# A change to a kernel

A Trainium2 kernel in Tile for eight cores. Each change is traced through the code before it is run; then its result is given, and at the end why.

## The inputs

From the reference program:

~~~python
D_MODEL = 2048
BATCH = 1
SEQ = 256
DEPTH = 1
CHUNK = 64
N_HEADS_M = 4
HEAD_DIM_M = 256
D_M = N_HEADS_M * HEAD_DIM_M
N_HEADS_SB = 8
HEAD_DIM_SB = 128
D_SB = N_HEADS_SB * HEAD_DIM_SB
CONV_W = 4
D_FF = 5632
D_PLE = 256
Q_BLOCK = 128
ALPHA = (2.0 * DEPTH) ** 0.25
BETA = (8.0 * DEPTH) ** -0.25
LN_EPS = 1e-5
NEG_BIG = -1e30
F_BIAS_LO = 3.0
F_BIAS_HI = 6.0
IN_COLS = 4 * D_M + 2 * N_HEADS_M + 3 * D_SB + 2 * D_MODEL
kernel_name = "hybrid_mlstm_stickbreaking_macaron_deepnorm"
_drawn_inputs = setup_float32
def setup_float32(seed: int = 0) -> dict:
    key = jax.random.key(0)
    ks = jax.random.split(key, 24)
    f32 = jnp.float32
    def nrm(k, shape, scale):
        return jax.random.normal(k, shape, f32) * scale
    col_scale = jnp.concatenate([
        jnp.ones((2 * D_M,), f32), jnp.full((D_M,), BETA, f32),
        jnp.ones((D_M + 2 * N_HEADS_M + 2 * D_SB,), f32), jnp.full((D_SB,), BETA, f32),
        jnp.ones((2 * D_MODEL,), f32)])
    f_bias = jnp.linspace(F_BIAS_LO, F_BIAS_HI, N_HEADS_M, dtype=f32)
    b_gates_m = jnp.concatenate([nrm(ks[5], (DEPTH, N_HEADS_M), 0.1),
                                 f_bias[None, :] + nrm(ks[6], (DEPTH, N_HEADS_M), 0.1)], axis=-1)
    return {
        "x": nrm(ks[0], (BATCH, SEQ, D_MODEL), 1.0),
        "p": nrm(ks[1], (DEPTH, BATCH, SEQ, D_PLE), 1.0),
        "ffn1_w1": nrm(ks[2], (DEPTH, D_MODEL, D_FF), D_MODEL ** -0.5),
        "ffn1_w3": nrm(ks[3], (DEPTH, D_MODEL, D_FF), D_MODEL ** -0.5),
        "ffn1_w2": nrm(ks[4], (DEPTH, D_FF, D_MODEL), BETA * D_FF ** -0.5),
        "ln1_g": 1.0 + nrm(ks[7], (DEPTH, D_MODEL), 0.02),
        "ln1_b": nrm(ks[8], (DEPTH, D_MODEL), 0.02),
        "w_in": nrm(ks[9], (DEPTH, D_MODEL, IN_COLS), D_MODEL ** -0.5) * col_scale,
        "b_gates_m": b_gates_m,
        "conv_m": nrm(ks[10], (DEPTH, CONV_W, 2 * D_M), CONV_W ** -0.5),
        "norm_m": 1.0 + nrm(ks[11], (DEPTH, D_M), 0.02),
        "w_up_m": nrm(ks[12], (DEPTH, D_M, D_MODEL), BETA * D_M ** -0.5),
        "w_up_sb": nrm(ks[13], (DEPTH, D_SB, D_MODEL), BETA * D_SB ** -0.5),
        "w_out": nrm(ks[14], (DEPTH, D_MODEL, D_MODEL), BETA * D_MODEL ** -0.5),
        "ln2_g": 1.0 + nrm(ks[15], (DEPTH, D_MODEL), 0.02),
        "ln2_b": nrm(ks[16], (DEPTH, D_MODEL), 0.02),
        "ffn2_w1": nrm(ks[17], (DEPTH, D_MODEL, D_FF), D_MODEL ** -0.5),
        "ffn2_w3": nrm(ks[18], (DEPTH, D_MODEL, D_FF), D_MODEL ** -0.5),
        "ffn2_w2": nrm(ks[19], (DEPTH, D_FF, D_MODEL), BETA * D_FF ** -0.5),
        "ln3_g": 1.0 + nrm(ks[20], (DEPTH, D_MODEL), 0.02),
        "ln3_b": nrm(ks[21], (DEPTH, D_MODEL), 0.02),
        "w_ple_gate": nrm(ks[22], (DEPTH, D_MODEL, D_MODEL), D_MODEL ** -0.5),
        "w_ple_proj": nrm(ks[23], (DEPTH, D_PLE, D_MODEL), D_PLE ** -0.5),
    }
def setup_float32(seed=0):
    import zlib
    import numpy as np
    out = dict(_drawn_inputs(seed))
    spreads = {}
    factors = {'ln1_g': 3.088,
     'ln1_b': 2.885,
     'norm_m': 8.0,
     'ln2_g': 3.022,
     'ln2_b': 3.196,
     'ln3_g': 3.201,
     'ln3_b': 3.073}
    for name, (base, spread) in spreads.items():
        noise = np.random.default_rng([zlib.crc32(name.encode()), seed]).standard_normal(out[name].shape)
        drawn = base * np.exp(spread * noise) if base else spread * noise
        out[name] = jnp.asarray(drawn.astype(out[name].dtype))
    for name, factor in factors.items():
        out[name] = (out[name] * factor).astype(out[name].dtype)
    return out
def setup_inputs():
    return {k: jnp.asarray(v).astype(jnp.bfloat16) for k, v in setup_float32(0).items()}
~~~

## The kernel

This version passes the check below. Parts that the changes do not touch are left out, as marked.

~~~python
from concourse import mybir
import concourse.bass as bass
from concourse.masks import make_identity
from concourse.replica_groups import get_cc_xor_peer_info
BF = mybir.dt.bfloat16
F32 = mybir.dt.float32
ACT = mybir.ActivationFunctionType
ALU = mybir.AluOpType
AX = mybir.AxisListType
ALPHA = 2.0 ** 0.25
EPS = 1e-5
VSUM = ((1, 1), (2, 1), (3, 0))
MERGE = ((1, 1), (2, 1))
ALL = ("core_a", "core_b", "hbm")
GROUPS = [list(range(8))]
def input_shard_spec():
    col = (None, None, ALL)
    row = (None, ALL, None)
    quad = (None, ("core_a", "core_b"), None)
    return {
        "ffn1_w1": col, "ffn1_w3": col, "ffn1_w2": quad,
        "ffn2_w1": col, "ffn2_w3": col, "ffn2_w2": quad,
        "w_up_m": col, "w_up_sb": col, "w_out": row,
        "w_ple_gate": col, "w_ple_proj": col,
    }
def kernel(tc, ins, outs):
    from contextlib import ExitStack
    with ExitStack() as es:
        _body(tc, ins, outs, es)
class Task:
    def __init__(self, gen, prio, r):
        self.gen, self.prio, self.r, self.req = gen, prio, r, None
class Sched:
    GAP = 0.15
    def __init__(self):
        self.ev, self.free, self.pool = {}, {}, {}
        self.tasks, self.end, self.cur, self.gate = [], 0.0, None, {}
    def fire(self, name, dt=0.0):
        self.ev[name] = self.end + dt
    def add_pool(self, kind, items):
        self.pool[kind] = [(0.0, it) for it in items]
    def get(self, kind):
        self.pool[kind].sort(key=lambda x: x[0])
        return self.pool[kind].pop(0)[1]
    def rel(self, kind, it):
        self.pool[kind].append((self.end, it))
    def spawn(self, gen, dt=0.2, prio=None):
        t = Task(gen, self.cur.prio if prio is None else prio, self.end + dt)
        self.tasks.append(t)
        self.advance(t, init=True)
# ... lines 51 to 75 left out
        for kind, n in needs.items():
# ... lines 77 to 106 left out
def _st(eng, dur, r=None, **needs):
    return (eng, dur, needs, r)
def _ev(*names):
    return ("ev", names)
def _body(tc, ins, outs, es):
    nc = tc.nc
    pid = nc.partition_id()
    ds = bass.ds
    V, S, G, T = nc.vector, nc.scalar, nc.gpsimd, nc.tensor
    ET = mybir.EngineType
    sch = Sched()
# ... lines 118 to 123 left out
    big = [xp.tile([128, 2, 8, 128], BF, name=f"big{h}") for h in range(2)]
    qb = [xp.tile([128, 2, 4, 128], BF, name=f"qb{h}") for h in range(2)]
    ydb = [xp.tile([128, 8, 256], BF, name=f"ydb{h}") for h in range(2)]
    xgb = [xp.tile([128, 2, 8, 128], BF, name=f"xgb{h}") for h in range(2)]
    hj1 = xp.tile([128, 256], BF, name="hj1")
    hj2 = [xp.tile([128, 128], BF, name=f"hj2{h}") for h in range(2)]
# ... lines 130 to 133 left out
    WINDOW = [8.0]
# ... lines 135 to 148 left out
    def a2a(dst, src):
        return exchange(dst, src, 1.46, rearrange="R p S f -> S p R f")
    def ag(dst, src, us=1.46, more=False):
        return exchange(dst, src, us, more, repeat="R p f -> S p R f")
    PB = "PE"
    sch.add_pool("ps", list(range(8)))
    sch.add_pool("f", list(range(8)))
    sch.add_pool("b", list(range(6)))
    def swap(mine, theirs, buf):
        sem = cc.sems[semi[0]]
        semi[0] += 1
        for arm in tc.SwitchCoreId([ET.Pool], n=128):
            peer = get_cc_xor_peer_info(arm.logical, 1, node_id_4=arm.node_id_4)
            cc.remote_dma(theirs(arm.logical % 2), mine(arm.logical % 2), remote_sem=sem, pid=peer.peer_pid,
                          routing_id=peer.peer_routing_id, dma_engine_mask=peer.peer_dma_mask)
        cc.wait_inc(sem, 16, acquire=[buf])
        start = min(max(clk[0], sch.end + 0.8), sch.end + 0.8 + 0.5 * WINDOW[0])
        clk[0] = max(clk[0], start) + 0.4
        return start + 0.8
    def psum(dt=F32):
        i = sch.get("ps")
        t = pp.tile([128, 512] if dt == F32 else [128, 1024], dt, tag=f"ps{i}", name=f"ps{i}")
        return i, t
    def ft(shape=(128, 256)):
        i = sch.get("f")
        return i, tp.tile(list(shape), F32, tag=f"f{i}", name=f"ft{i}", bufs=1)
    def bt_(shape=(128, 256)):
        i = sch.get("b")
        return i, tp.tile(list(shape), BF, tag=f"b{i}", name=f"bt{i}", bufs=1)
    def cpy(eng, out, in_):
        if eng is S:
            return S.copy(out, in_)
        return eng.tensor_copy(out, in_)
    S.preload_act_table_set("natural_log_exp_and_others")
    inflight = []
    def ld(name):
        sch.ev[name] = clk[0] + 1.55
    pending_gate = [None]
    def sync_after(i, p):
        tc.add_manual_dep(i.ins, p.ins.name, mybir.DependencyInfo(
            mybir.DependencyClass.Sync, mybir.DependencyReason.DATA), reason="bounded queue")
    def dma(out, in_, us):
        i = nc.sync.dma_start(out=out, in_=in_)
        clk[0] = max(clk[0], sch.end + 1.25) + 0.985 * us
        if pending_gate[0] is not None:
            for g in pending_gate[0].split():
                sync_after(i, sch.gate[g])
            pending_gate[0] = None
        tot = us
        for j, (p, d) in enumerate(reversed(inflight)):
            tot += d
            if tot > WINDOW[0] and j >= 2:
                sync_after(i, p)
                break
        inflight.append((i, us))
        return i
    x = ins["x"][0]
    xr = x.rearrange("(h p) d -> p h d", p=128)
    xin = wp.tile([128, 2, 2048], BF, tag="wu", name="xin")
    class FFN:
        pass
    def alloc_ffn(n):
        f = FFN()
        ta, tc_ = ("wA", "wC") if n == 1 else ("wC", "wA")
        f.a = wp.tile([128, 16, 704], BF, tag=ta, name="w1t")
        f.b = wp.tile([128, 16, 704], BF, tag="wB", name="w3t")
        f.c = wp.tile([128, 6, 2048], BF, tag=tc_, name="w2t") if n == 1 else None
        f.tl = wp.tile([128, 16, 128], BF, tag="wtl", name="wtl")
        f.w1 = ins[f"ffn{n}_w1"][0].rearrange("(k p) f -> p k f", p=128)
        f.w3 = ins[f"ffn{n}_w3"][0].rearrange("(k p) f -> p k f", p=128)
        f.w2 = ins[f"ffn{n}_w2"][0]
        return f
    def send_hj(buf, name, needs):
        yield _ev(needs)
        yield _st("G", 0.1)
        sch.ev[name] = swap(lambda a: buf[0:64, :], lambda a: buf[64:128, :], buf[:])
        sch.fire("sent_" + name)
    def load_g1(f, k, n=2):
        for k0 in range(k, k + 2, n):
            dma(f.a[:, k0:k0 + n, 0:384], f.w1[:, k0:k0 + n, 0:384], 0.3 * n)
            dma(f.b[:, k0:k0 + n, 0:384], f.w3[:, k0:k0 + n, 0:384], 0.3 * n)
            if n == 1:
                ld(f"ldk{k0}")
    def load_g2(f, k):
        dma(f.a[:, k:k + 4, 384:704], f.w1[:, k:k + 4, 384:704], 1.0)
        dma(f.b[:, k:k + 4, 384:704], f.w3[:, k:k + 4, 384:704], 1.0)
    def load_w2(f, n):
        w2r = f.w2.rearrange("(a j) d -> a j d", a=2)
        mine = w2r[ds(par, 1), 0:640].rearrange("a (k p) d -> p (a k) d", p=128)
        own, other = 256 * par, 256 - 256 * par
        for i, a in enumerate((par, 1 - par)):
            tl = w2r[ds(a, 1), 640:704].rearrange("a p (q c) -> p (a q) c", q=4)
            dma(f.c[64 * i:64 * i + 64, 5, 0:1024].rearrange("p (q c) -> p q c", q=4), tl[:, :, ds(own, 256)], 0.4)
        for q in range(4):
            for i, off in enumerate((other, own)):
                o = 512 * q + 256 * (1 - i)
                dma(f.c[:, 0:5, o:o + 256], mine[:, :, ds(off + 512 * q, 256)], 1.0)
            ld(f"w2{n}{q}")
    par, hd = pid % 2, pid // 2
    f1 = alloc_ffn(1)
    for c in range(8):
        dma(xin[:, :, 256 * c:256 * c + 256], xr[:, :, 256 * c:256 * c + 256], 0.4)
        ld(f"ldx{c}")
        load_g1(f1, 2 * c, 2 if c else 1)
        ld(f"ldg{c}")
    for k in range(0, 16, 4):
        load_g2(f1, k)
        ld(f"ldh{k // 4}")
    ld("g21")
    load_w2(f1, 1)
    zw = cp.tile([128, 512], BF, name="zw")
    V.memset(zw[:], 0.0)
    zb = zw[:, 0:128]
    ident = cp.tile([128, 128], BF, name="ident")
    make_identity(nc, ident[:])
    identh = cp.tile([128, 128], BF, name="identh")
    V.tensor_scalar_mul(identh[:], ident[:], 0.5)
    def const(shape, val, name, dt=F32):
        t = cp.tile(shape, dt, name=name)
        V.memset(t[:], val)
        return t
    def tri(src, name, dt, fill, base, cf, cm):
        t = cp.tile([128, 128], dt, name=name)
        G.affine_select(out=t[:], in_=src[:], compare_op=ALU.is_ge, fill=fill, base=base,
                        pattern=[[cf, 128]], channel_multiplier=cm)
        return t
    ones_n = const([128, 128], 1.0 / 2048.0, "ones_n")
    epsc = const([128, 1], EPS, "epsc")
# ... lines 277 to 285 left out
    strict = tri(onef, "strict", F32, 0.0, -1, 1, -1)
    base = par * 1024 + hd * 256
    prow = cp.tile([128, 128], BF, name="prow")
    V.memset(prow[:], 0.0)
    pin = ap_.tile([128, 2, 256], BF, name="pin")
    bg = cp.tile([1, 8], BF, name="bg")
    def load_params():
        q = G
        for i, nm in enumerate(("ln1_g", "ln1_b", "ln2_g", "ln2_b", "ln3_g", "ln3_b")):
            q.dma_start(out=prow[16 * i:16 * i + 16, :], in_=ins[nm][0].rearrange("(m p) -> m p", p=128))
        q.dma_start(out=prow[96:97, :], in_=ins["norm_m"][0:1, ds(pid * 128, 128)])
        for c in range(2):
            q.dma_start(out=prow[97 + 4 * c:101 + 4 * c, :], in_=ins["conv_m"][0][:, ds(base + 128 * c, 128)])
        q.dma_start(out=bg[:], in_=ins["b_gates_m"][0:1, :])
    load_params()
    sch.ev["params"] = 16.0
    bgd = cp.tile([1, 2], F32, name="bgd")
    pcol = cp.tile([128, 128], F32, name="pcol")
# ... lines 304 to 306 left out
    diag = cp.tile([128, 8, 128], BF, name="diag")
    pT = ap_.tile([128, 2, 256], BF, name="pT")
    xT = wp.tile([128, 16, 256], BF, tag="wo", name="xT")
    hT = ap_.tile([128, 5, 256], BF, name="hT")
    res = [ap_.tile([128, 16, 16], F32, name=f"res{h}") for h in range(2)]
    def setup_params():
# ... lines 313 to 319 left out
        yield _st("V", 0.15)
        V.tensor_copy(bgd[:, 0:1], bg[:, ds(hd, 1)])
        V.tensor_copy(bgd[:, 1:2], bg[:, ds(hd + 4, 1)])
        sch.spawn(diags())
    def p_transpose():
        yield _ev("sent_a2A", "pin")
        yield _st("P", 0.3, ps=1)
        ip, pst = psum(BF)
        for h in range(2):
            for kk in range(2):
                T.transpose(pst[:, kk * 256 + h * 128:kk * 256 + h * 128 + 128],
                            pin[:, h, kk * 128:kk * 128 + 128], ident[:])
        yield _st("S", 0.5)
        S.copy(pT[:].rearrange("p k t -> p (k t)"), pst[:, 0:512])
        sch.rel("ps", ip)
        sch.fire("pT", 0.2)
    def diags():
        for i in range(8):
            yield _st("G", 0.58)
            G.tensor_scalar_mul(diag[:, i, :], ident[:], pcol[:, 97 + i:98 + i])
        sch.fire("diag")
    def first_res():
        yield _ev("xT7")
        for h in range(2):
            yield _st("V", 0.2)
            V.tensor_scalar_mul(res[h][:], xT[:, :, ds(pid * 16 + 128 * h, 16)], ALPHA)
        sch.fire("res0")
    srcs = [None, None]
    def evac(out, in_, name):
        e = "S" if sch.free.get("S", 0) <= sch.free.get("V", 0) else "V"
        yield _st(e, 0.33)
        sch.gate["a" + name[1:]] = cpy(S if e == "S" else V, out, in_)
        sch.fire(name)
    def y_partial(h, q, n, passes):
        if q == 0:
            srcs[h] = xp.tile([128, 2, 8, 128], BF, tag=f"src{h}", name=f"src{h}")
        sv = srcs[h][:, q // 2].rearrange("p s (m t) -> p m s t", t=16)
        for hf in range(2):
# ... lines 358 to 365 left out
            def ev_(hf=hf, ip=ip, ps=ps):
                yield from evac(sv[:, 4 * (q % 2) + 2 * hf:4 * (q % 2) + 2 * hf + 2],
                                ps[:, 0:256].rearrange("p (m s t) -> p m s t", m=2, s=8),
                                f"y{n}{'AB'[h]}{2 * q + hf}")
                sch.rel("ps", ip)
            sch.spawn(ev_())
    def chain(h, idn, n):
        li = n - 1
        c = "AB"[h]
        arr = []
        for z_ in range(2):
            yield _ev(*[f"y{n}{c}{4 * z_ + i}" for i in range(4)])
            yield _st("G", 0.1)
            arr.append(exchange(big[h][:, z_], srcs[h][:, z_], 0.73, rearrange="R p S f -> S p R f"))
            sch.fire(f"sent_a{n}{c}{z_}")
        sch.fire(f"sent_a{n}{c}")
# ... lines 382 to 385 left out
        st = tp.tile([128, 64], F32, tag="st", name="st")
# ... lines 387 to 442 left out
        var = tp.tile([128, 32], F32, tag="var", name="var")
# ... lines 444 to 475 left out
    def send_x(h, n, z_, src, ib):
        c = "AB"[h]
        if (n, h, z_) == (1, 1, 0):
            yield _ev("sent_qk0")
        yield _st("G", 0.1)
        one = (n, h) in MERGE
        t = ag(xgb[h][:, z_], src, 0.73, more=one and z_ == 0)
        if z_:
            sch.rel("b", ib)
            sch.ev[f"x{n}{c}"] = t - (0.0 if one else 0.4)
            sch.fire(f"sent_x{n}{c}")
    def next_res(h, li, z3, iz, lb):
        yield _st("V", 0.34)
        V.tensor_tensor(res[h][:], z3, lb(), ALU.add)
        sch.rel("f", iz)
        yield _st("V", 0.34)
        V.tensor_scalar_mul(res[h][:], res[h][:], ALPHA)
        sch.fire(f"res{li + 1}{'AB'[h]}")
    def xgv(h, k):
        return xgb[h][:, k // 8, :, 16 * (k % 8):16 * (k % 8) + 16]
    def sigmoid(e, in_, n):
        d = 0.07 + n * 0.00104
        yield _st("V", d)
        V.tensor_scalar(e, in_, -1.0, 80.0, ALU.mult, ALU.min)
        yield _st("S", d)
        S.activation(e, e, ACT.Exp)
        yield _st("S", d)
        S.activation(e, e, ACT.Ln, bias=1.0)
        yield _st("S", d)
        S.activation(e, e, ACT.Exp, scale=-1.0)
    def silu_mul(out, p1, p3, np_, n, banks, name):
        d = 0.07 + n * 0.00104
        yield _st("V", 0.0, f=1)
        ie, ef = ft()
        e = ef[0:np_, 0:n]
        yield from sigmoid(e, p1, n)
        yield _st("V", d)
        V.tensor_tensor(e, p1, e, ALU.mult)
        yield _st("V", d)
        V.tensor_tensor(out, e, p3, ALU.mult)
        sch.rel("f", ie)
        for b in banks:
            sch.rel("ps", b)
        sch.fire(name)
    def up_tile(f, n, h, rhs, j):
        t0 = 128 * h
        nm = f"h{n}{'AB'[h]}{j}"
        yield _st("P", 1.06 if n == 1 or j == 5 else 0.53, ps=1)
        ip, ps = psum()
        if j == 5:
            for k in range(16):
                T.matmul(ps[:, 0:128], lhsT=f.tl[:, k, :], rhs=rhs(k), start=(k == 0), stop=(k == 15))
            sch.spawn(silu_mul(hj2[h][0:64, :], ps[0:64, 0:128], ps[64:128, 0:128], 64, 128, [ip], nm))
            return
        for i, w in enumerate((f.a, f.b)):
            if i == 1:
                yield _st("P", 1.06 if n == 1 else 0.53, r=0.0)
            for k in range(16):
                if k == 8 and n == 2:
                    yield _st("P", 0.53, r=0.0)
                T.matmul(ps[:, 128 * i:128 * i + 128], lhsT=w[:, k, 128 * j:128 * j + 128], rhs=rhs(k),
                         start=(k == 0), stop=(k == 15))
        sch.spawn(silu_mul(hT[:, j, t0:t0 + 128], ps[:, 0:128], ps[:, 128:256], 128, 128, [ip], nm))
    def w2out(f, n, h):
        c = "AB"[h]
        t0 = 128 * h
        yield _ev(*[f"h{n}{c}{j}" for j in range(5)], *(["y1A7"] if n == 1 and h else []))
        w, ci = f().c, 1 if n == 1 else 3
        hj = hj1[:, t0:t0 + 128] if n == 1 else hj2[h][:]
        srcs[h] = xp.tile([128, 2, 8, 128], BF, tag=f"src{h}", name=f"src{h}")
        for z_ in range(2):
            sv = srcs[h][:, z_].rearrange("p s (m t) -> p m s t", t=16)
            yield _ev(f"w2{n}{2 * z_}", f"w2{n}{2 * z_ + 1}")
            for i in range(4):
                q, joint = 2 * z_ + i % 2, i // 2
                if joint:
                    yield _ev(f"hj1" if n == 1 else f"hj2{h}")
                yield _st("P", 2 * (5 + joint) * 0.067, ps=1)
                ip, ps = psum()
                for mm in range(2):
                    o = ps[:, mm * 128:mm * 128 + 128]
                    c0 = 512 * q + 256 * (1 - joint) + 128 * mm
                    for k in range(5):
                        T.matmul(o, lhsT=w[:, k, c0:c0 + 128], rhs=hT[:, k, t0:t0 + 128], start=(k == 0),
                                 stop=(k == 4 and not joint))
                    if joint:
                        c0 = 256 * q + 128 * mm
                        T.matmul(o, lhsT=w[:, 5, c0:c0 + 128], rhs=hj, start=False, stop=True)
                def ev_(i=i, ip=ip, ps=ps, sv=sv, z_=z_, joint=joint):
                    m0 = 4 * (i % 2) + (2 * par if joint else 2 - 2 * par)
                    yield from evac(sv[:, ds(m0, 2)], ps[:, 0:256].rearrange("p (m s t) -> p m s t", m=2, s=8),
                                    f"y{ci}{c}{4 * z_ + i}")
                    sch.rel("ps", ip)
                sch.spawn(ev_())
        if h == 1:
            sch.fire("ffn1_done" if n == 1 else "w2B")
    def tails(f, n):
        yield _ev(f"g2{n}")
        for i, w in enumerate((f().a, f().b)):
            yield _st("V", 0.6)
            V.tensor_copy(f().tl[:, :, 64 * i:64 * i + 64], w[:, :, 640:704])
        sch.fire(f"tl{n}")
    def ffn1_g1():
        a, b = f1.a, f1.b
        bk = []
        def xcp(e, c, pst, half, ip, last):
            o = xT[:, 2 * c:2 * c + 2, :].rearrange("p k t -> p (k t)")
            yield _st(e, 0.3)
            cpy(V if e == "V" else S, o[:, 256 * half:256 * half + 256], pst[:, 256 * half:256 * half + 256])
            sch.fire(f"xT{c}{half}")
            if half == 1:
                sch.fire(f"xT{c}")
            if last:
                sch.rel("ps", ip)
        def xpose(c):
            yield _ev(f"ldx{c}")
            for kk in range(2):
                if kk == 0 or c == 0:
                    yield _st("P", 0.22 if c < 3 else 0.26, ps=1)
                    ip, pst = psum(BF)
                for h in range(2):
                    T.transpose(pst[:, kk * 256 + h * 128:kk * 256 + h * 128 + 128],
                                xin[:, h, (2 * c + kk) * 128:(2 * c + kk) * 128 + 128], ident[:])
                if c == 0:
                    sch.spawn(xcp("VS"[kk], c, pst, kk, ip, True))
            if c:
                sch.spawn(xcp("V", c, pst, 0, ip, False))
                sch.spawn(xcp("S", c, pst, 1, ip, True))
        def acc(k, js=range(3)):
            for j in js:
                for i, w in enumerate((a, b)):
                    T.matmul(bk[j][1][:, 256 * i:256 * i + 256], lhsT=w[:, k, 128 * j:128 * j + 128], rhs=xT[:, k, :],
                             start=False, stop=(k == 15 and i == 1))
        for j in range(3):
            yield _st("P", 0.27, ps=1)
            bk.append(psum())
            T.matmul(bk[j][1][:, 0:512], lhsT=zb, rhs=zw[:], start=True, stop=False)
        yield from xpose(0)
        for c in range(8):
            if c == 0:
                yield _ev("ldk0", "xT00")
                yield _st("P", 0.7)
                acc(0)
                yield from xpose(1)
                yield _ev("ldk1", "xT0")
                yield _st("P", 0.65)
                acc(1)
                continue
            if c < 7:
                yield from xpose(c + 1)
            yield _ev(f"ldg{c}", f"xT{c}", f"xT{c}0")
            if c == 7:
                break
            yield _st("P", (1.3, 1.53, 1.57)[min(c, 3) - 1])
            for k in (2 * c, 2 * c + 1):
                acc(k)
        def nm(j):
            yield from silu_mul(hT[:, j, :], bk[j][1][:, 0:256], bk[j][1][:, 256:512], 128, 256,
                                [bk[j][0]], f"h1A{j}")
            sch.fire(f"h1B{j}")
        for j in range(3):
            yield _st("P", 0.53)
            for k in (14, 15):
                acc(k, (j,))
            sch.spawn(nm(j))
        sch.fire("g1_done")
    def ffn1_g2(kind):
        yield _ev("g1_done")
        banks = []
        for g in range(4):
            ks = range(4 * g, 4 * g + 4)
            if kind == 5:
                yield _ev(f"tl1{g}")
                yield _st("P", 0.53, ps=0 if g else 1)
                if g == 0:
                    banks = [psum()]
                for k in ks:
                    T.matmul(banks[0][1][:, 0:256], lhsT=f1.tl[:, k, :], rhs=xT[:, k, :], start=(k == 0), stop=(k == 15))
                continue
            n = 256 if kind == 3 else 128
            yield _ev(f"ldh{g}")
            yield _st("P", 1.06 if kind == 3 else 0.53, ps=0 if g else 2)
            if g == 0:
                banks = [psum() for _ in range(2)]
            for k in ks:
                for i, w in enumerate((f1.a, f1.b)):
                    T.matmul(banks[i][1][:, 0:n], lhsT=w[:, k, 128 * kind:128 * kind + 128], rhs=xT[:, k, 0:n],
                             start=(k == 0), stop=(k == 15))
        def act():
            ids = [b[0] for b in banks]
            if kind == 5:
                pb = banks[0][1]
                yield from silu_mul(hj1[0:64, :], pb[0:64, 0:256], pb[64:128, 0:256], 64, 256, ids, "h1J")
                return
            yield from silu_mul(hT[:, kind, 0:n], banks[0][1][:, 0:n], banks[1][1][:, 0:n], 128, n, ids, f"h1A{kind}")
            if kind == 3:
                sch.fire("h1B3")
        sch.spawn(act())
        sch.fire(f"up_a{kind}")
    def tails1():
        for g in range(4):
            yield _ev(f"ldh{g}")
            for i, w in enumerate((f1.a, f1.b)):
                yield _st("V", 0.2)
                V.tensor_copy(f1.tl[:, 4 * g:4 * g + 4, 64 * i:64 * i + 64], w[:, 4 * g:4 * g + 4, 640:704])
            sch.fire(f"tl1{g}")
        sch.fire("mid")
    def ffn1_rest():
        xb = lambda k: xT[:, k, 128:256]
        yield _ev("up_a3", "up_a4", "up_a5")
        yield from up_tile(f1, 1, 1, xb, 4)
        sch.fire("up_done")
    w_in = ins["w_in"][0].rearrange("(k p) f -> p k f", p=128)
    wif8 = wp.tile([128, 16, 8], BF, name="wif8")
    wif = wp.tile([128, 16, 33], BF, name="wif")
    ws = wp.tile([128, 2, 16, 256], BF, tag="ws", name="ws")
    wsb = wp.tile([128, 3, 16, 128], BF, name="wsb")
    dma(wif8[:], w_in[:, :, 4096:4104], 0.9)
    ld("wif8")
    def ws_load(i, k):
        dma(ws[:, i, k:k + 4], w_in[:, k:k + 4, ds(base + 2048 * i, 256)], 0.8)
        if k == 12:
            ld(f"ws{i}")
    for k in (0, 4):
        ws_load(0, k)
    W = FFN()
    W.f2 = None
    def gated(name, gate):
        yield _ev("sent_" + name)
        pending_gate[0] = gate
        WINDOW[0] = 4.5
    def loads2():
        def wsb_load(i):
            off = (4104, 5128, 6152)[i]
            for k in range(0, 16, 4):
                dma(wsb[:, i, k:k + 4], w_in[:, k:k + 4, ds(pid * 128 + off, 128)], 0.73)
        def wg_load(i, ks):
            off = (7176, 9224)[i]
            for k in ks:
                dma(W.wg[:, i, k:k + 4], w_in[:, k:k + 4, ds(pid * 256 + off, 256)], 0.8)
            ld(f"wg{i}")
        yield _ev("up_done", "sent_a1A0")
        pending_gate[0] = "a1A3"
        WINDOW[0] = 4.5
        for k in (8, 12):
            ws_load(0, k)
        yield from gated("a1A", "a1A7")
        for k in range(0, 16, 4):
            ws_load(1, k)
        W.wg = wp.tile([128, 2, 16, 256], BF, tag="wA", name="wg")
        wg_load(0, range(0, 8, 4))
        yield from gated("x1A", "x1A")
        wg_load(0, range(8, 16, 4))
        wsb_load(0)
# ... lines 730 to 735 left out
        W.wu = wp.tile([128, 2, 8, 256], BF, tag="wu", name="wu")
# ... lines 737 to 741 left out
        W.wpp = wp.tile([128, 2, 256], BF, name="wpp")
# ... lines 743 to 746 left out
        W.wo = wp.tile([128, 2, 2048], BF, tag="wo", name="wo")
# ... lines 748 to 767 left out
        W.wpg = wp.tile([128, 16, 256], BF, tag="ws", name="wpg")
# ... lines 769 to 773 left out
        W.f2.c = wp.tile([128, 6, 2048], BF, tag="wA", name="w2t2")
        load_w2(W.f2, 2)
    pre = ap_.tile([128, 2, 260], BF, name="pre")
    carry = ap_.tile([1, 2], F32, name="carry")
    ucol = ap_.tile([128, 2], F32, name="ucol")
    vfull = ap_.tile([128, 2, 2, 128], BF, name="vfull")
    svt = ap_.tile([128, 2, 128], BF, name="svt")
    skT = ap_.tile([128, 256], BF, name="skT")
    sqT = [ap_.tile([128, 128], BF, name=f"sqT{h}") for h in range(2)]
    og = ap_.tile([128, 2, 128], F32, name="og")
    sg = [ap_.tile([128, 2, 256], F32, name=f"sg{h}") for h in range(2)]
    ysrc = [xp.tile([128, 2, 128], BF, name=f"ys{h}") for h in range(2)]
    def setup_mixer():
        yield _ev("mid")
        yield _st("V", 0.5)
        V.memset(wif[:], 0.0)
        V.memset(pre[:, :, 0:4], 0.0)
        yield _ev("wif8")
        yield _st("V", 0.2)
        V.tensor_copy(wif[:, :, 0:1], wif8[:, :, ds(hd, 1)])
        V.tensor_copy(wif[:, :, 32:33], wif8[:, :, ds(hd + 4, 1)])
        sch.fire("wif")
    def proj(h, w, ps):
        for k in range(16):
            T.matmul(ps, lhsT=w(k), rhs=xgv(h, k), start=(k == 0), stop=(k == 15))
    def conv_pre(h, ip, ps):
        t0 = 128 * h
        yield _st("V", 0.34)
        V.tensor_copy(pre[:, :, 4 + t0:4 + t0 + 128], ps[:, 0:256].rearrange("p (i t) -> p i t", i=2))
        sch.rel("ps", ip)
        sch.fire(f"pre{h}")
# ... lines 805 to 817 left out
    def vo_copy(h, ip, ps):
        yield _st("S", 0.3)
        S.copy(qb[h][:, ds(par, 1), 2:4, :].rearrange("p z a b -> p (z a b)"), ps[:, 0:256])
        sch.rel("ps", ip)
        sch.fire(f"vo{h}")
    def front_q(h):
        t0 = 128 * h
        yield _ev(f"x1{'AB'[h]}", "ws0")
        for i in range(2):
            yield _st("P", 1.06, ps=1 if i == 0 else 0)
            if i == 0:
                ip, ps = psum()
            proj(h, lambda k: ws[:, 0, k, 128 * i:128 * i + 128], ps[:, 128 * i:128 * i + 128])
        sch.spawn(conv_pre(h, ip, ps))
        yield _ev("ws1")
        yield _st("P", 1.06, ps=1)
        iv, pv = psum()
        proj(h, lambda k: ws[:, 1, k, 0:128], pv[:, 0:128])
        yield _ev(f"pre{h}", "diag")
        yield _st("P", 0.55, ps=1)
        ip, ps2 = psum()
        for i in range(2):
            for j in range(4):
                T.matmul(ps2[:, 128 * i:128 * i + 128], lhsT=diag[:, 4 * i + j, :],
                         rhs=pre[:, i, t0 + 1 + j:t0 + 1 + j + 128], start=(j == 0), stop=(j == 3))
        sch.spawn(conv_silu(h, ip, ps2))
        yield _st("P", 1.06)
        proj(h, lambda k: ws[:, 1, k, 128:256], pv[:, 128:256])
        sch.spawn(vo_copy(h, iv, pv))
        if h == 1:
            sch.fire("ws_done")
    def front_g(h):
        yield _ev(f"x1{'AB'[h]}", "wif")
        yield _st("P", 1.06, ps=1)
        ip, ps = psum()
        proj(h, lambda k: wif[:, k, :], ps[0:33, 0:128])
        sch.spawn(gates_if(h, ip, ps))
    def gates_if(h, ip, ps):
        g4 = tp.tile([1, 6, 128], F32, tag="g4", name="g4", bufs=1)
# ... lines 857 to 906 left out
    def front_sb(h):
        t0 = 128 * h
        yield _ev(f"x1{'AB'[h]}", "wsbqk")
        for i in range(2):
            yield _st("P", 1.06, ps=1 if i == 0 else 0)
            if i == 0:
                ip, ps = psum()
            proj(h, lambda k: wsb[:, i, k, :], ps[:, 128 * i:128 * i + 128])
        def cps():
            yield _st("S", 0.2)
            S.mul(sqT[h][:], ps[:, 0:128], 128.0 ** -0.5)
            yield _st("V", 0.2)
            V.tensor_copy(skT[:, t0:t0 + 128], ps[:, 128:256])
            sch.rel("ps", ip)
            sch.fire(f"sqk{h}")
        sch.spawn(cps())
        yield _ev("wsb")
        yield _st("P", 1.06, ps=1)
        iv, pv = psum()
        proj(h, lambda k: wsb[:, 2, k, :], pv[:, 0:128])
        def cpv():
            yield _st("S", 0.2, b=1)
            ib, vT = bt_()
            S.copy(vT[:, 0:128], pv[:, 0:128])
            sch.rel("ps", iv)
            yield _st("P", 0.07, ps=1)
            it, pst = psum(BF)
            T.transpose(pst[:, 0:128], vT[:, 0:128], ident[:])
            sch.rel("b", ib)
            yield _st("S", 0.2)
            S.copy(svt[:, h, :], pst[:, 0:128])
            sch.rel("ps", it)
            sch.fire(f"sv{h}")
        sch.spawn(cpv())
    def sb_attn(h):
        yield _ev(f"sqk{h}")
        n = h + 1
        w = 128 * n
        d = 0.07 + w * 0.00104
        yield _st("P", 0.07 * n, ps=1)
        ip, ps = psum()
        for s_ in range(n):
            T.matmul(ps[:, 128 * s_:128 * s_ + 128], lhsT=skT[:, 128 * s_:128 * s_ + 128], rhs=sqT[h][:], start=True, stop=True)
        yield _st("S", d, f=2)
        i1, t1 = ft()
        i2, sp = ft()
        S.activation(t1[:, 0:w], ps[:, 0:w], ACT.Abs)
        yield _st("S", d)
        S.activation(t1[:, 0:w], t1[:, 0:w], ACT.Exp, scale=-1.0)
        yield _st("S", d)
        S.activation(t1[:, 0:w], t1[:, 0:w], ACT.Ln, bias=1.0)
        yield _st("V", d)
        V.scalar_tensor_tensor(sp[:, 0:w], ps[:, 0:w], 0.0, t1[:, 0:w], ALU.max, ALU.add)
        sch.rel("ps", ip)
        sch.rel("f", i1)
        dg = slice(128 * h, 128 * h + 128)
        yield _st("V", 0.2)
        V.tensor_tensor(sp[:, dg], sp[:, dg], strict[:], ALU.mult)
        yield _st("P", 0.4 + 0.7 * h, ps=1)
        ip, pe = psum()
        for s_ in range(n):
            o = pe[:, 128 * s_:128 * s_ + 128]
            T.matmul(o, lhsT=skT[:, 128 * s_:128 * s_ + 128], rhs=sqT[h][:], start=True, stop=False)
            if s_ == h:
                T.matmul(o, lhsT=ident[:], rhs=negm[:], start=False, stop=False)
            for s2 in range(s_ + 1, n):
                T.matmul(o, lhsT=negones[:], rhs=sp[:, 128 * s2:128 * s2 + 128], start=False, stop=False)
            T.matmul(o, lhsT=ntri[:], rhs=sp[:, 128 * s_:128 * s_ + 128], start=False, stop=True)
        sch.rel("f", i2)
        yield _st("S", d, b=1)
        ib, att = bt_()
        S.activation(att[:, 0:w], pe[:, 0:w], ACT.Exp)
        sch.rel("ps", ip)
        sch.fire(f"att{h}")
        yield _ev(f"att{h}", f"sv{h}")
        yield _st("P", 0.15, ps=1)
        ip, py = psum()
        for s_ in range(n):
            T.matmul(py[:, 0:128], lhsT=svt[:, s_, :], rhs=att[:, 128 * s_:128 * s_ + 128], start=(s_ == 0), stop=(s_ == n - 1))
        sch.rel("b", ib)
        yield _st("S", 0.2)
        sch.gate[f"ysb{h}"] = S.copy(ysrc[h][:, 1, :], py[:, 0:128])
        sch.rel("ps", ip)
        sch.fire(f"ysb{h}")
    def m_attn(h):
# ... lines 992 to 994 left out
        def vpart():
            yield _st("P", 0.14, ps=1)
            it, pst = psum(BF)
            for c in range(2):
                T.transpose(pst[:, 128 * c:128 * c + 128], qb[h][:, 0, 2 + c, :], ident[:])
            yield _st("S", 0.3)
            S.copy(vfull[:, h].rearrange("p c t -> p (c t)"), pst[:, 0:256])
            sch.rel("ps", it)
            sch.fire(f"vf{h}")
            yield from sigmoid(og[:, h, :], qb[h][:, 1, ds(par + 2, 1), :].rearrange("p a t -> p (a t)"), 128)
            sch.fire(f"og{h}")
        sch.spawn(vpart())
        yield _st("P", 0.14 * n, ps=1)
        ip, ps = psum()
# ... lines 1009 to 1016 left out
        iP, P = bt_()
# ... lines 1018 to 1031 left out
        hh = tp.tile([128, 2, 2, 128], BF, tag="hh", name="hh", bufs=1)
# ... lines 1033 to 1040 left out
        def floor_term():
            yield _st("V", 0.2)
            V.scalar_tensor_tensor(em[:, 128:256], pn[:, 0:128], -1.0, em[:, 0:128], ALU.mult, ALU.max)
            yield _st("V", 0.2)
            V.tensor_tensor(em[:, 128:256], em[:, 128:256], pn[:, 0:128], ALU.max)
            sch.rel("ps", ip)
            yield _st("V", 0.2)
            V.scalar_tensor_tensor(em[:, 128:256], em[:, 128:256], EPS, em[:, 128:256], ALU.mult, ALU.mult)
            sch.fire(f"dn{h}")
        sch.spawn(floor_term(), dt=0.0)
# ... lines 1051 to 1088 left out
    def ggates(h):
        for i in range(2):
            yield _ev(f"wg{i}", f"x1{'AB'[h]}")
            for c in range(2):
                for g in range(2):
                    yield _st("P", 0.53, ps=0 if c + g else 1)
                    if c + g == 0:
                        ip, ps = psum()
                    for k in range(8 * g, 8 * g + 8):
                        T.matmul(ps[:, 128 * c:128 * c + 128], lhsT=W.wg[:, i, k, 128 * c:128 * c + 128], rhs=xgv(h, k),
                                 start=(k == 0), stop=(k == 15))
            def sgt(i=i, ip=ip, ps=ps):
                yield from sigmoid(sg[h][:, i], ps[:, 0:256], 256)
                sch.rel("ps", ip)
                sch.fire(f"gg{h}{i}")
            sch.spawn(sgt())
        if h == 1:
            sch.fire("gates_done")
    def back(h):
        yield _ev(f"y{h}", *(["gg00", "gg01"] if h == 0 else []))
        yd = ydb[h][:].rearrange("p r (i t) -> p r i t", i=2)
        t12, ids = [], []
        for i in range(2):
            yield _st("P", 1.06, ps=1)
            ip, pu = psum()
            for c in range(2):
                for r in range(8):
                    T.matmul(pu[:, 128 * c:128 * c + 128], lhsT=W.wu[:, i, r, 128 * c:128 * c + 128],
                             rhs=yd[:, r, i, :], start=(r == 0), stop=(r == 7))
            def mulg(i=i, ip=ip, pu=pu):
                yield _ev(f"gg{h}{i}", f"wu{h}{i}", *([f"mul{h}"] if i else []))
                yield _st("V", 0.34, f=1)
                it, t = ft()
                ids.append(it)
                t12.append(t)
                V.tensor_tensor(t[:], pu[:, 0:256], sg[h][:, i], ALU.mult)
                sch.rel("ps", ip)
                sch.fire(f"mul{h}")
                if i == 1:
                    yield _st("V", 0.34, b=1)
                    W.mg = bt_()
                    V.tensor_tensor(W.mg[1][:], t12[0][:], t12[1][:], ALU.add)
                    for it in ids:
                        sch.rel("f", it)
                    sch.fire(f"mg{h}")
            sch.fire(f"wu{h}{i}", 0.2)
            sch.spawn(mulg())
        yield _ev(f"mg{h}", "wo")
        ib, mg = W.mg
        for q in range(4):
            yield from y_partial(h, q, 2, lambda m: [
                (W.wo[:, k, 128 * m:128 * m + 128], mg[:, 128 * k:128 * k + 128]) for k in range(2)])
        sch.rel("b", ib)
    def up2(h):
        yield _ev("g12", f"x2{'AB'[h]}")
        for j in (0, 1, 2, 3, 5, 4):
            if j == 3:
                yield _ev("g22")
            if j == 5:
                yield _ev("tl2")
            yield from up_tile(W.f2, 2, h, lambda k: xgv(h, k), j)
    ppj = ap_.tile([128, 2, 256], F32, name="ppj")
    def pproj():
        yield _ev("pT")
        for h in range(2):
            yield _st("P", 0.27, ps=1)
            ip, ps = psum()
            for k in range(2):
                T.matmul(ps[:, 0:256], lhsT=pT[:, k, 128 * h:128 * h + 128], rhs=W.wpp[:, k, :], start=(k == 0), stop=(k == 1))
            def cp_(h=h, ip=ip, ps=ps):
                yield _st("S", 0.3)
                S.copy(ppj[:, h, :], ps[:, 0:256])
                sch.rel("ps", ip)
                if h == 1:
                    sch.fire("ppj")
            sch.spawn(cp_())
    def ple(h):
        yield _ev(f"x3{'AB'[h]}", "wpg", "ppj", "st3B")
        tok = slice(128 * h, 128 * h + 128)
        xk = xgb[h][:].rearrange("p z r (t k) -> p z (r t) k", k=8)
        yield _st("V", 0.25, b=2)
        ix, xs = bt_((128, 2, 128))
        io, os_ = bt_()
        V.tensor_copy(xs[:].rearrange("p c t -> p t c"),
                      xk[:, ds(pid // 4, 1), :, ds(pid % 4 * 2, 2)].rearrange("p z t c -> p (z t) c"))
        tx = sch.end + 0.2
        def colhalf(c, ip, ps, px):
            yield _ev("sgt")
            yield _st("S", 0.2, f=1)
            ie, ef = ft()
            e = ef[:, 0:128]
            S.activation(e, ps[:, 0:128], ACT.Sigmoid)
            sch.rel("ps", ip)
            yield _st("V", 0.2)
            V.tensor_tensor(e, ppj[:, h, 128 * c:128 * c + 128], e, ALU.mult)
            yield _st("V", 0.2)
            sch.gate[f"o{h}{c}"] = V.tensor_tensor(os_[:, 128 * c:128 * c + 128], px[1][:, 128 * c:128 * c + 128], e, ALU.add)
            if c == 1:
                sch.rel("ps", px[0])
            sch.rel("f", ie)
            sch.fire(f"o{h}{c}")
        pss = []
        for z_ in range(2):
            for c in range(2):
                yield _st("P", 0.54, ps=0 if z_ else 1, r=0.0)
                if z_ == 0:
                    pss.append(psum())
                for k in range(8 * z_, 8 * z_ + 8):
                    T.matmul(pss[c][1][:, 0:128], lhsT=xk[:, z_, :, k % 8], rhs=W.wpg[:, k, 128 * c:128 * c + 128],
                             start=(k == 0), stop=(k == 15))
                if z_ and c == 0:
                    yield _st("P", 0.14, ps=1, r=tx)
                    px = psum(BF)
                    for cc_ in range(2):
                        T.transpose(px[1][:, 128 * cc_:128 * cc_ + 128], xs[:, cc_, :], ident[:])
                    sch.rel("b", ix)
                if z_:
                    sch.spawn(colhalf(c, pss[c][0], pss[c][1], px))
        od = big[h][:].rearrange("p z r c -> p (z r c)").rearrange("p (r c) -> p r c", r=8)
        if h == 0:
            yield _ev("o00", "o01")
            yield _st("G", 0.1)
            ag(od, os_[:])
        for c in range(2 * h):
            yield _ev(f"o{h}{c}")
            yield _st("G", 0.1)
            ag(od[:, :, 128 * c:128 * c + 128], os_[:, 128 * c:128 * c + 128], 0.73)
        sch.rel("b", io)
        if h == 0:
            yield _ev("o11")
        out_i = nc.sync.dma_start(out=outs[0][0][tok, :].rearrange("t (r c) -> t r c", r=8), in_=od)
        if h == 0:
            sync_after(out_i, sch.gate["o11"])
        if h == 1:
            sch.fire("all_done")
    def warm():
        def burst():
            yield _st("P", 0.4, ps=1, idle=0.3)
            ip, ps = psum()
            for i in range(6):
                T.matmul(ps[:, 0:128], lhsT=ident[:], rhs=ident[:], start=True, stop=True)
            sch.rel("ps", ip)
        yield ("t", 2.0)
        for _ in range(4):
            yield from burst()
        yield _ev("sent_a1A")
        while "all_done" not in sch.ev:
            yield from burst()
    sch.run([
        loads2(), setup_params(), setup_mixer(), first_res(), tails1(), tails(lambda: W.f2, 2),
        chain(0, identh, 1), chain(1, identh, 1),
        send_hj(hj1, "hj1", "h1J"), send_hj(hj2[0], "hj20", "h2A5"), send_hj(hj2[1], "hj21", "h2B5"), chain(0, ident, 2), chain(1, ident, 2),
        chain(0, identh, 3), chain(1, identh, 3),
        m_attn(0), sb_attn(0), back(0), m_attn(1), sb_attn(1), back(1),
        w2out(lambda: f1, 1, 0), ffn1_g1(), ffn1_g2(3), ffn1_g2(4), ffn1_g2(5), ffn1_rest(), w2out(lambda: f1, 1, 1),
        front_q(0), front_g(0), front_q(1), front_sb(0), front_g(1), ggates(0), front_sb(1), ggates(1),
        ple(1), up2(0), up2(1), w2out(lambda: W.f2, 2, 0), p_transpose(), pproj(), w2out(lambda: W.f2, 2, 1), ple(0), warm(),
    ])
    print("estimated", sch.end)
~~~

## The check

Each version is built for the chip and then run in the instruction-level simulator with its race detector on. The run must end, and the outputs must be finite and agree with the reference within bounds. A version can fail by a data race, a semaphore race, a deadlock, NaN or inf, wrong values, a read of memory that it has not written, or a refusal by the build. The simulator fills memory that was never written with NaN and refuses most reads of bytes that still belong to an earlier tile. Tile gives a tile its slot at its first write; tiles of one tag take their slots in the order in which the code first writes them, while other ready work may be reordered; a deadlock over slots is found when the kernel is built.

## Change 1, to the kernel above

~~~diff
--- before.py
+++ after.py
@@ -225,24 +225,27 @@
         sch.fire("sent_" + name)
     def load_g1(f, k, n=2):
         for k0 in range(k, k + 2, n):
-            dma(f.a[:, k0:k0 + n, 0:384], f.w1[:, k0:k0 + n, 0:384], 0.3 * n)
-            dma(f.b[:, k0:k0 + n, 0:384], f.w3[:, k0:k0 + n, 0:384], 0.3 * n)
+            dma(f.a[:, k0:k0 + n, 0:320], f.w1[:, k0:k0 + n, 0:320], 0.25 * n)
+            dma(f.b[:, k0:k0 + n, 0:320], f.w3[:, k0:k0 + n, 0:320], 0.25 * n)
             if n == 1:
                 ld(f"ldk{k0}")
     def load_g2(f, k):
-        dma(f.a[:, k:k + 4, 384:704], f.w1[:, k:k + 4, 384:704], 1.0)
-        dma(f.b[:, k:k + 4, 384:704], f.w3[:, k:k + 4, 384:704], 1.0)
+        dma(f.a[:, k:k + 4, 320:704], f.w1[:, k:k + 4, 320:704], 1.2)
+        dma(f.b[:, k:k + 4, 320:704], f.w3[:, k:k + 4, 320:704], 1.2)
+    def col(j):
+        return slice(128 * j + 64 * (j > 1), 128 * j + 64 * (j > 1) + 128)
     def load_w2(f, n):
         w2r = f.w2.rearrange("(a j) d -> a j d", a=2)
-        mine = w2r[ds(par, 1), 0:640].rearrange("a (k p) d -> p (a k) d", p=128)
+        mine = [w2r[ds(par, 1), r0:r1].rearrange("a (k p) d -> p (a k) d", p=128) for r0, r1 in ((0, 256), (320, 704))]
         own, other = 256 * par, 256 - 256 * par
         for i, a in enumerate((par, 1 - par)):
-            tl = w2r[ds(a, 1), 640:704].rearrange("a p (q c) -> p (a q) c", q=4)
+            tl = w2r[ds(a, 1), 256:320].rearrange("a p (q c) -> p (a q) c", q=4)
             dma(f.c[64 * i:64 * i + 64, 5, 0:1024].rearrange("p (q c) -> p q c", q=4), tl[:, :, ds(own, 256)], 0.4)
         for q in range(4):
             for i, off in enumerate((other, own)):
                 o = 512 * q + 256 * (1 - i)
-                dma(f.c[:, 0:5, o:o + 256], mine[:, :, ds(off + 512 * q, 256)], 1.0)
+                dma(f.c[:, 0:2, o:o + 256], mine[0][:, :, ds(off + 512 * q, 256)], 0.4)
+                dma(f.c[:, 2:5, o:o + 256], mine[1][:, :, ds(off + 512 * q, 256)], 0.6)
             ld(f"w2{n}{q}")
     par, hd = pid % 2, pid // 2
     f1 = alloc_ffn(1)
@@ -339,7 +342,7 @@
             G.tensor_scalar_mul(diag[:, i, :], ident[:], pcol[:, 97 + i:98 + i])
         sch.fire("diag")
     def first_res():
-        yield _ev("xT7")
+        yield _ev("xT7", "xT70")
         for h in range(2):
             yield _st("V", 0.2)
             V.tensor_scalar_mul(res[h][:], xT[:, :, ds(pid * 16 + 128 * h, 16)], ALPHA)
@@ -533,7 +536,7 @@
             for k in range(16):
                 if k == 8 and n == 2:
                     yield _st("P", 0.53, r=0.0)
-                T.matmul(ps[:, 128 * i:128 * i + 128], lhsT=w[:, k, 128 * j:128 * j + 128], rhs=rhs(k),
+                T.matmul(ps[:, 128 * i:128 * i + 128], lhsT=w[:, k, col(j)], rhs=rhs(k),
                          start=(k == 0), stop=(k == 15))
         sch.spawn(silu_mul(hT[:, j, t0:t0 + 128], ps[:, 0:128], ps[:, 128:256], 128, 128, [ip], nm))
     def w2out(f, n, h):
@@ -570,10 +573,10 @@
         if h == 1:
             sch.fire("ffn1_done" if n == 1 else "w2B")
     def tails(f, n):
-        yield _ev(f"g2{n}")
+        yield _ev(f"g1{n}")
         for i, w in enumerate((f().a, f().b)):
             yield _st("V", 0.6)
-            V.tensor_copy(f().tl[:, :, 64 * i:64 * i + 64], w[:, :, 640:704])
+            V.tensor_copy(f().tl[:, :, 64 * i:64 * i + 64], w[:, :, 256:320])
         sch.fire(f"tl{n}")
     def ffn1_g1():
         a, b = f1.a, f1.b
@@ -601,88 +604,85 @@
             if c:
                 sch.spawn(xcp("V", c, pst, 0, ip, False))
                 sch.spawn(xcp("S", c, pst, 1, ip, True))
-        def acc(k, js=range(3)):
+        def acc(k, js=range(2)):
             for j in js:
                 for i, w in enumerate((a, b)):
-                    T.matmul(bk[j][1][:, 256 * i:256 * i + 256], lhsT=w[:, k, 128 * j:128 * j + 128], rhs=xT[:, k, :],
+                    T.matmul(bk[j][1][:, 256 * i:256 * i + 256], lhsT=w[:, k, col(j)], rhs=xT[:, k, :],
                              start=False, stop=(k == 15 and i == 1))
-        for j in range(3):
-            yield _st("P", 0.27, ps=1)
+        def tail(c):
+            yield _ev(f"tl1{c}")
+            yield _st("P", 0.27)
+            for k in (2 * c, 2 * c + 1):
+                T.matmul(bk[2][1][:, 0:256], lhsT=f1.tl[:, k, :], rhs=xT[:, k, :], start=(k == 0), stop=(k == 15))
+        for j in range(2):
+            yield _st("P", 0.27, ps=2 - j)
             bk.append(psum())
             T.matmul(bk[j][1][:, 0:512], lhsT=zb, rhs=zw[:], start=True, stop=False)
+        bk.append(psum())
         yield from xpose(0)
         for c in range(8):
             if c == 0:
                 yield _ev("ldk0", "xT00")
-                yield _st("P", 0.7)
+                yield _st("P", 0.5)
                 acc(0)
                 yield from xpose(1)
                 yield _ev("ldk1", "xT0")
-                yield _st("P", 0.65)
+                yield _st("P", 0.45)
                 acc(1)
+                yield from tail(0)
                 continue
             if c < 7:
                 yield from xpose(c + 1)
             yield _ev(f"ldg{c}", f"xT{c}", f"xT{c}0")
             if c == 7:
                 break
-            yield _st("P", (1.3, 1.53, 1.57)[min(c, 3) - 1])
+            yield _st("P", (0.87, 1.02, 1.05)[min(c, 3) - 1])
             for k in (2 * c, 2 * c + 1):
                 acc(k)
+            yield from tail(c)
         def nm(j):
             yield from silu_mul(hT[:, j, :], bk[j][1][:, 0:256], bk[j][1][:, 256:512], 128, 256,
                                 [bk[j][0]], f"h1A{j}")
             sch.fire(f"h1B{j}")
-        for j in range(3):
+        for j in range(2):
             yield _st("P", 0.53)
             for k in (14, 15):
                 acc(k, (j,))
             sch.spawn(nm(j))
         sch.fire("g1_done")
+        yield from tail(7)
+        ps = bk[2][1]
+        sch.spawn(silu_mul(hj1[0:64, :], ps[0:64, 0:256], ps[64:128, 0:256], 64, 256, [bk[2][0]], "h1J"))
     def ffn1_g2(kind):
         yield _ev("g1_done")
-        banks = []
+        n = 128 if kind == 4 else 256
         for g in range(4):
-            ks = range(4 * g, 4 * g + 4)
-            if kind == 5:
-                yield _ev(f"tl1{g}")
-                yield _st("P", 0.53, ps=0 if g else 1)
-                if g == 0:
-                    banks = [psum()]
-                for k in ks:
-                    T.matmul(banks[0][1][:, 0:256], lhsT=f1.tl[:, k, :], rhs=xT[:, k, :], start=(k == 0), stop=(k == 15))
-                continue
-            n = 256 if kind == 3 else 128
             yield _ev(f"ldh{g}")
-            yield _st("P", 1.06 if kind == 3 else 0.53, ps=0 if g else 2)
+            yield _st("P", n * 0.00415, ps=0 if g else 2)
             if g == 0:
                 banks = [psum() for _ in range(2)]
-            for k in ks:
+            for k in range(4 * g, 4 * g + 4):
                 for i, w in enumerate((f1.a, f1.b)):
-                    T.matmul(banks[i][1][:, 0:n], lhsT=w[:, k, 128 * kind:128 * kind + 128], rhs=xT[:, k, 0:n],
+                    T.matmul(banks[i][1][:, 0:n], lhsT=w[:, k, col(kind)], rhs=xT[:, k, 0:n],
                              start=(k == 0), stop=(k == 15))
         def act():
-            ids = [b[0] for b in banks]
-            if kind == 5:
-                pb = banks[0][1]
-                yield from silu_mul(hj1[0:64, :], pb[0:64, 0:256], pb[64:128, 0:256], 64, 256, ids, "h1J")
-                return
-            yield from silu_mul(hT[:, kind, 0:n], banks[0][1][:, 0:n], banks[1][1][:, 0:n], 128, n, ids, f"h1A{kind}")
-            if kind == 3:
-                sch.fire("h1B3")
+            yield from silu_mul(hT[:, kind, 0:n], banks[0][1][:, 0:n], banks[1][1][:, 0:n], 128, n,
+                                [b[0] for b in banks], f"h1A{kind}")
+            if kind < 4:
+                sch.fire(f"h1B{kind}")
         sch.spawn(act())
         sch.fire(f"up_a{kind}")
     def tails1():
-        for g in range(4):
-            yield _ev(f"ldh{g}")
+        for c in range(8):
+            yield _ev(f"ldg{c}")
             for i, w in enumerate((f1.a, f1.b)):
-                yield _st("V", 0.2)
-                V.tensor_copy(f1.tl[:, 4 * g:4 * g + 4, 64 * i:64 * i + 64], w[:, 4 * g:4 * g + 4, 640:704])
-            sch.fire(f"tl1{g}")
+                yield _st("V", 0.13)
+                V.tensor_copy(f1.tl[:, 2 * c:2 * c + 2, 64 * i:64 * i + 64], w[:, 2 * c:2 * c + 2, 256:320])
+            sch.fire(f"tl1{c}")
         sch.fire("mid")
     def ffn1_rest():
         xb = lambda k: xT[:, k, 128:256]
-        yield _ev("up_a3", "up_a4", "up_a5")
+        yield _ev("up_a2", "up_a3", "up_a4")
         yield from up_tile(f1, 1, 1, xb, 4)
         sch.fire("up_done")
     w_in = ins["w_in"][0].rearrange("(k p) f -> p k f", p=128)
@@ -1141,8 +1141,8 @@
         sch.rel("b", ib)
     def up2(h):
         yield _ev("g12", f"x2{'AB'[h]}")
-        for j in (0, 1, 2, 3, 5, 4):
-            if j == 3:
+        for j in (0, 1, 5, 2, 3, 4):
+            if j == 2:
                 yield _ev("g22")
             if j == 5:
                 yield _ev("tl2")
@@ -1240,7 +1240,7 @@
         send_hj(hj1, "hj1", "h1J"), send_hj(hj2[0], "hj20", "h2A5"), send_hj(hj2[1], "hj21", "h2B5"), chain(0, ident, 2), chain(1, ident, 2),
         chain(0, identh, 3), chain(1, identh, 3),
         m_attn(0), sb_attn(0), back(0), m_attn(1), sb_attn(1), back(1),
-        w2out(lambda: f1, 1, 0), ffn1_g1(), ffn1_g2(3), ffn1_g2(4), ffn1_g2(5), ffn1_rest(), w2out(lambda: f1, 1, 1),
+        w2out(lambda: f1, 1, 0), ffn1_g1(), ffn1_g2(2), ffn1_g2(3), ffn1_g2(4), ffn1_rest(), w2out(lambda: f1, 1, 1),
         front_q(0), front_g(0), front_q(1), front_sb(0), front_g(1), ggates(0), front_sb(1), ggates(1),
         ple(1), up2(0), up2(1), w2out(lambda: W.f2, 2, 0), p_transpose(), pproj(), w2out(lambda: W.f2, 2, 1), ple(0), warm(),
     ])
~~~

### Trace

1. The hunks in order.
 - `load_g1`: columns 0:320 of f.a and f.b. `load_g2`: 320:704. New `col(j)`.
 - `load_w2`: `mine` becomes two views (rows 0:256 and 320:704), the tail rows become 256:320, and two DMAs replace one per quarter and side.
 - `first_res`: also waits for `xT70`.
 - `up_tile`: slices by `col(j)`. `tails`: waits `g1{n}`, copies 256:320.
 - `ffn1_g1`: two accumulating banks plus `bk[2]` for the tail, with `tail(c)` and `silu_mul` into `hj1`.
 - `ffn1_g2`: kinds 2, 3, 4; the kind 5 branch is gone. `tails1`: eight steps, events `tl10`..`tl17`.
 - `ffn1_rest`: waits `up_a2..4`. `up2`: order 0, 1, 5, 2, 3, 4. Run list adjusted.

2. Column map. `col(j)` gives 0:128, 128:256, 320:448, 448:576, 576:704 for j = 0..4. With the tail at 256:320, all 704 columns are covered once. Loads: `load_g1` covers j = 0, 1 and the tail; `load_g2` covers j = 2, 3, 4. Readers of j ≥ 2 are `ffn1_g2`, which waits `ldh{g}` (k 4g..4g+3, matching `load_g2`), `ffn1_rest` after `up_a4`, and `up2`, which waits `g22` at j = 2. Every read has its writer.

3. Does hT block j meet the right w2 rows? `mine[0]` is rows 0:256, two blocks of 128, into `f.c[:, 0:2]`. `mine[1]` is rows 320:704, 384 rows, three blocks, into `f.c[:, 2:5]`. Block 2 starts at row 320, as `col(2)` does; block 4 at 576. Slot 5 gets rows 256:320 of half `par` at partitions 0:64 and of half `1 - par` at 64:128, matching `hj[0:64]` (own) and the peer's part. Shapes are [128, 2, 256] and [128, 3, 256] on both sides; the sliced a dimension has size 1, so `(a k)` still merges. The `w2{n}{q}` event follows all four DMAs of a quarter. The contraction is consistent.

4. Tail weights of FFN 1. `tails1` at c: `yield _ev(f"ldg{c}")`, then `f1.tl[:, 2c:2c+2, ...]` from `w[:, 2c:2c+2, 256:320]`. For c = 0, `load_g1` ran with n=1 over k = 0, 1 before `ldg0`; c = 3 covers k = 6, 7; c = 7 covers 14, 15. `fire(f"tl1{c}")` comes after both copies, and `tail(c)` waits on it before reading the same k. All sixteen k are written before use.

5. `tail(c)` accumulation in `bk[2]`. Trips: tail(0) k = 0, 1 with start at k = 0; tail(1)..tail(6) k = 2..13; the c = 7 trip breaks, the j loop finishes `acc`, and `yield from tail(7)` does k = 14, 15 with stop. One group alone in columns 0:256 of its own bank, so the PSUM page's danger of a second `first_mm` clearing another group's bits in that bank does not arise. `bk[0]` and `bk[1]` are zeroed over 512 columns with start=True and continue with start=False. Closed.

6. Is xT ready for each tail? For c = 0 the code has waited `xT00` and `xT0`, covering k = 0 and k = 1. For c ≥ 1 it waits `xT{c}` and `xT{c}0`. tail(7) follows the c = 7 event wait. `first_res` reads all k; xT7 comes from the S half and xT70 from the V half, and it now waits for both. Earlier c halves were waited by `ffn1_g1` only, but each V copy precedes in V emission order the later one subject to the unseen scheduler; the old wait was weaker, and the xpose tasks are emitted in c order with about a microsecond between them. The added wait only narrows the exposure.

7. Can `get` pop an empty pool? At j = 0, `ps=2` is required and one taken; at j = 1, `ps=1` is required, one taken for `bk[1]`, then `bk.append(psum())` takes another without a request. With eight banks at the start, the printed early users are `warm` after t = 2.0 holding one, while `setup_params` waits partly unseen and `params` is at 16.0. At least two remain. The tile made here is first written in tail(0), but its pool index is not released until its `silu_mul` ends, so no other tile of that tag comes between. Closed.

8. Hold and wait on banks in `ffn1_g2`. Three kinds take two each at g = 0: six, while `bk` may still hold up to three. A kind that cannot get two waits holding none. The `bk` holders end through `nm` and the tail silu, which need only a temporary f slot; running kinds wait only on `ldh`. No cycle.

9. Names. `nm` fires h1A and h1B for 0, 1; kinds 2 and 3 fire both; kind 4 fires h1A4 with n = 128; `ffn1_rest` gives h1B4 for tokens 128:256. `w2out` waits j = 0..4. `h1J` comes from the new silu and releases `bk[2]`. `up_a5` and `tl1` have no other printed waiter; part of `loads2` is left out.

10. Does the earlier hj1 swap overtake anything? It still follows hj1[0:64] being written and uses its own semaphore; hj1 has its own tile, and hj1[64:128] is written only remotely. It was already the first data exchange, since the first y chain waits on `hj1`. The start-up code is left out.

11. Reuse of slots. `wg` takes tag wA after `up_done` and `sent_a1A0`. Could it be written before `tails1` ends reading f1.a? `sent_a1A0` needs joint y tiles, which need `hj1`, `h1J`, tail(7), `tl17`: the last copy is emitted earlier. The second wtl tile is first written after `g12`, when f1.tl has no reader left. Ordered.

12. `tails(…, 2)` on `g12`: it reads 256:320 for all k. `up2` reads all sixteen k of j = 0 after the same event, so `g12` marks that load complete. Could V now stall in a cycle? The DMAs and their gate instructions are emitted before `g12`, hence before these copies; here the dependencies between them point backwards only. `up2` waits `tl2` for j = 5 and `g22` before j = 2.

13. Operands. The tail silu takes e at partitions 0:64 in SBUF and p3 at 64:128 in PSUM; one PSUM tensor input per Vector instruction satisfies the PSUM rule in the Trainium skill, and the pair is not two SBUF inputs. Matmul outputs stay within one 2 KiB bank.

14. Weighing: no fault found. The riskiest new access is the read of `f1.tl` by `tail(c)`, closed by `yield _ev(f"tl1{c}")`; next the row remapping, closed by `(0, 256), (320, 704)` agreeing with `col`. What remains is the unseen scheduler and loader code. The forecast is a pass.

Verdict before the run: it passes the check (chance of passing: 88 in 100).

### Result

The version passed the check.

## Why change 1 passed

A near version read memory that it had not written, or went out of bounds:

~~~text
concourse.bass_interp.WorkerFailure: Worker process crashed during simulation: 1 (exit code 1), 2 (exit code 1), 3 (exit code 1), 4 (exit code 1), 5 (exit code 1), 6 (exit code 1), 7 (exit code 1), 8 (exit code 1)
Worker 1 raised RuntimeError: Attempt to read data for sbuf tensor xT_246 (id: 43) accessed memory that's partially uninitialized
(The other workers' errors are in this exception's `raised`, and on stderr.)
~~~

From that version to this one:

~~~diff
--- before.py
+++ after.py
@@ -343,5 +343,5 @@
         sch.fire("diag")
     def first_res():
-        yield _ev("xT7")
+        yield _ev("xT7", "xT70")
         for h in range(2):
             yield _st("V", 0.2)
~~~

The place where this could most easily have broken is `first_res`, which scales columns of all sixteen blocks of `xT`.

`xpose(7)` spawns two copies: half 0 on V, firing `xT70` and writing block 14; half 1 on S, firing `xT7` and writing block 15. The V and S copies advance separately, so `xT7` says nothing about block 14.

The change puts sixteen small `tails1` copies on V behind `ldg0` to `ldg7`, beside those half-0 copies. In the base `tails1` waited on `ldh`, which left V freer while the transposes ran. There only that order, and no event, put the V half first (likely; the scheduler's lines are left out).

The near version waited on `xT7` alone and stopped with `xT_246` "partially uninitialized". The message does not name the block; the unwritten V half, block 14, is likely. `yield _ev("xT7", "xT70")` keeps the read from being emitted before that copy.

The deciding rule comes from the code and the message: Tile by itself orders a read only after writes already emitted, and the simulator refuses most reads of bytes nobody has written, this one included. Block 12 has no wait of its own in `first_res`; it rests on the V order, and this run met no fault there.

On a chip. No chip run of this version is shown, and a pass in the simulator leaves that open.

The trace in hindsight. The forecast was right. Step 6 decided it: it saw that `xT7` comes from the S half and `xT70` from the V half, and that `first_res` now waits for both. It did not link the need for the wait to the V copies that `tails1` adds, and the last step ranked the read of `f1.tl` as riskiest instead.



Step 6 leaned on the unseen scheduler for the earlier halves, and step 12 inferred what `g12` marks from the reads in `up2`, the loader lines being left out. The pass settles both for this schedule only, and likewise the bank count; the row remapping of `w2` does not depend on the schedule, and the agreeing outputs bear it out.

To carry over. When a change adds early work to one engine, check each event that stands for a tile written in parts by two engines: a reader of the whole tile must be emitted after every part's write, by a wait for that part's event or by an event or order that implies it.
